# Final RMS norm, second token half: moving part of the column sums earlier on TensorE, and building the diagonal of inverse RMS values with per-partition scalars

A Trainium2 kernel in raw Bass, reviewed for correctness before it was run.

## The reference

~~~python
import math
import jax, jax.numpy as jnp
from jax import lax
import numpy as np
D_MODEL = 1024
BATCH = 1
SEQ = 512
DEPTH = 2
N_MIXERS = 2
D_FF = 2816
EPS = 1e-6
A_HEADS = 4
A_DK = 128
A_DV = 256
A_QK = A_HEADS * A_DK
A_V = A_HEADS * A_DV
A_CONV = 4
A_CHUNK = 64
A_PROJ = 2 * A_QK + 2 * A_V + 2 * A_HEADS
B_HEADS = 4
B_DH = 128
B_DV = 2 * B_DH
B_QK = B_HEADS * 2 * B_DH
B_V = B_HEADS * B_DV
B_PROJ = 2 * B_QK + B_V
ROPE_THETA = 500000.0
ROPE_DIM = B_DH // 4
Q_BLOCK = 128
N_A = (DEPTH + 1) // 2
N_B = DEPTH // 2
kernel_name = "hybrid_mlstm_diffattn_macaron_adaln"
def rmsnorm(x, g):
    x32 = x.astype(jnp.float32)
    y = x32 * lax.rsqrt(jnp.mean(x32 * x32, -1, keepdims=True) + EPS)
    return (y * g.astype(jnp.float32)).astype(x.dtype)
def modulate(x, g, shift, scale):
    return rmsnorm(x, g) * (1.0 + scale[:, None, :]) + shift[:, None, :]
def swiglu(h, w13, w2):
    gate, up = jnp.split(h @ w13, 2, axis=-1)
    return (jax.nn.silu(gate) * up) @ w2
def rope_partial(x, cos, sin):
    half = ROPE_DIM // 2
    c = cos[:, :, None, None, :]
    s = sin[:, :, None, None, :]
    x1 = x[..., :half]
    x2 = x[..., half:ROPE_DIM]
    return jnp.concatenate([x1 * c - x2 * s, x2 * c + x1 * s, x[..., ROPE_DIM:]], axis=-1)
def mlstm_cell(q, k, v, log_i, log_f):
    nb, H, S, dk = q.shape
    dv = v.shape[-1]
    L = A_CHUNK
    nc = S // L
    def to_chunks(t):
        return jnp.moveaxis(t.reshape(nb, H, nc, L, *t.shape[3:]), 2, 0)
    xs = tuple(to_chunks(t) for t in (q, k, v, log_i, log_f))
    causal = jnp.tril(jnp.ones((L, L), dtype=bool))
    def step(carry, inp):
        C, n, m = carry
        qc, kc, vc, ic, fc = inp
        b = jnp.cumsum(fc, axis=-1)
        a = b + m[..., None]
        dlog = jnp.where(causal, b[..., :, None] - b[..., None, :] + ic[..., None, :], -jnp.inf)
        m_t = jnp.maximum(a, dlog.max(-1))
        dw = jnp.exp(dlog - m_t[..., None])
        inter = jnp.exp(a - m_t)
        s = jnp.einsum('bhtd,bhsd->bhts', qc, kc) * dw
        num = inter[..., None] * jnp.einsum('bhtd,bhvd->bhtv', qc, C) + jnp.einsum('bhts,bhsv->bhtv', s, vc)
        den = inter * jnp.einsum('bhtd,bhd->bht', qc, n) + s.sum(-1)
        h = num / jnp.maximum(jnp.abs(den), jnp.exp(-m_t))[..., None]
        b_last = b[..., -1]
        wlog = b_last[..., None] - b + ic
        m_new = jnp.maximum(b_last + m, wlog.max(-1))
        decay = jnp.exp(b_last + m - m_new)
        w = jnp.exp(wlog - m_new[..., None])
        C_new = decay[..., None, None] * C + jnp.einsum('bhs,bhsv,bhsd->bhvd', w, vc, kc)
        n_new = decay[..., None] * n + jnp.einsum('bhs,bhsd->bhd', w, kc)
        return (C_new, n_new, m_new), h
    init = (jnp.zeros((nb, H, dv, dk), jnp.float32),
            jnp.zeros((nb, H, dk), jnp.float32),
            jnp.zeros((nb, H), jnp.float32))
    _, hs = lax.scan(step, init, xs)
    return jnp.moveaxis(hs, 0, 2).reshape(nb, H, S, dv)
def mlstm_mixer(h, w_in, conv_w, conv_b, b_if, norm_g, w_out):
    nb, S, _ = h.shape
    p = h @ w_in
    qk, v, o, gates = jnp.split(p, [2 * A_QK, 2 * A_QK + A_V, 2 * A_QK + 2 * A_V], axis=-1)
    qk = lax.conv_general_dilated(qk, conv_w[:, None, :], window_strides=(1,),
                                  padding=[(A_CONV - 1, 0)],
                                  dimension_numbers=('NWC', 'WIO', 'NWC'),
                                  feature_group_count=2 * A_QK) + conv_b
    qk = jax.nn.silu(qk)
    q, k = jnp.split(qk, 2, axis=-1)
    def heads(t, d):
        return t.reshape(nb, S, A_HEADS, d).transpose(0, 2, 1, 3).astype(jnp.float32)
    q = heads(q, A_DK)
    k = heads(k, A_DK) * (A_DK ** -0.5)
    v = heads(v, A_DV)
    gates = (gates + b_if).astype(jnp.float32).transpose(0, 2, 1)
    log_i = gates[:, :A_HEADS]
    log_f = jax.nn.log_sigmoid(gates[:, A_HEADS:])
    hh = mlstm_cell(q, k, v, log_i, log_f).transpose(0, 2, 1, 3)
    hh = hh * lax.rsqrt(jnp.mean(hh * hh, -1, keepdims=True) + EPS)
    hh = hh.reshape(nb, S, A_V) * norm_g.astype(jnp.float32)
    y = (jax.nn.sigmoid(o.astype(jnp.float32)) * hh).astype(h.dtype)
    return y @ w_out
def diff_attn_mixer(h, cos, sin, w_in, lam, norm_g, w_out, lam_init):
    nb, S, _ = h.shape
    p = h @ w_in
    q, k, v = jnp.split(p, [B_QK, 2 * B_QK], axis=-1)
    q = rope_partial(q.reshape(nb, S, B_HEADS, 2, B_DH).astype(jnp.float32), cos, sin) * (B_DH ** -0.5)
    k = rope_partial(k.reshape(nb, S, B_HEADS, 2, B_DH).astype(jnp.float32), cos, sin)
    v = v.reshape(nb, S, B_HEADS, B_DV).astype(jnp.float32).transpose(0, 2, 1, 3)
    lf = lam.astype(jnp.float32)
    lam_full = jnp.exp(jnp.sum(lf[0] * lf[1])) - jnp.exp(jnp.sum(lf[2] * lf[3])) + lam_init
    q = q.transpose(0, 2, 3, 1, 4)
    k = k.transpose(0, 2, 3, 1, 4)
    n_blk = S // Q_BLOCK
    qb = jnp.moveaxis(q.reshape(nb, B_HEADS, 2, n_blk, Q_BLOCK, B_DH), 3, 0)
    k_idx = jnp.arange(S)
    def block(args):
        qblk, bi = args
        q_idx = bi * Q_BLOCK + jnp.arange(Q_BLOCK)
        s = jnp.einsum('bhcqd,bhckd->bhcqk', qblk, k)
        s = jnp.where(k_idx[None, :] <= q_idx[:, None], s, -jnp.inf)
        pr = jax.nn.softmax(s, axis=-1)
        a = pr[:, :, 0] - lam_full * pr[:, :, 1]
        return jnp.einsum('bhqk,bhkd->bhqd', a, v)
    o = lax.map(block, (qb, jnp.arange(n_blk)))
    o = jnp.moveaxis(o, 0, 2).reshape(nb, B_HEADS, S, B_DV).transpose(0, 2, 1, 3)
    o = o * lax.rsqrt(jnp.mean(o * o, -1, keepdims=True) + EPS) * norm_g.astype(jnp.float32) * (1.0 - lam_init)
    return o.reshape(nb, S, B_V).astype(h.dtype) @ w_out
def setup_inputs(seed: int = 0) -> dict:
    key = jax.random.key(seed)
    ks = jax.random.split(key, 24)
    f32 = jnp.float32
    def nrm(k, shape, scale):
        return jax.random.normal(k, shape, f32) * scale
    x = nrm(ks[0], (BATCH, SEQ, D_MODEL), 1.0)
    c = nrm(ks[1], (BATCH, D_MODEL), 1.0)
    offs = jax.random.randint(ks[2], (BATCH, 1), 0, 1024, dtype=jnp.int32)
    positions = (offs + jnp.arange(SEQ, dtype=jnp.int32)[None, :]).astype(jnp.int32)
    ada_w = nrm(ks[3], (DEPTH, D_MODEL, 9 * D_MODEL), 0.3 * D_MODEL ** -0.5)
    ada_base = jnp.zeros((DEPTH, 3, 3, D_MODEL), f32).at[:, :, 2, :].set(1.0)
    ada_b = (ada_base + nrm(ks[4], (DEPTH, 3, 3, D_MODEL), 0.02)).reshape(DEPTH, 9 * D_MODEL)
    norm_g = 1.0 + nrm(ks[5], (DEPTH, 3, D_MODEL), 0.02)
    ffn_w13 = nrm(ks[6], (DEPTH, 2, D_MODEL, 2 * D_FF), D_MODEL ** -0.5)
    ffn_w2 = nrm(ks[7], (DEPTH, 2, D_FF, D_MODEL), D_FF ** -0.5)
    a_w_in = nrm(ks[8], (N_A, D_MODEL, A_PROJ), D_MODEL ** -0.5)
    a_conv_w = nrm(ks[9], (N_A, A_CONV, 2 * A_QK), A_CONV ** -0.5)
    a_conv_b = nrm(ks[10], (N_A, 2 * A_QK), 0.02)
    i_bias = nrm(ks[11], (N_A, A_HEADS), 0.1)
    f_bias = jnp.linspace(3.0, 6.0, A_HEADS, dtype=f32)[None, :] + nrm(ks[12], (N_A, A_HEADS), 0.1)
    a_b_if = jnp.concatenate([i_bias, f_bias], axis=-1)
    a_norm_g = 1.0 + nrm(ks[13], (N_A, A_V), 0.02)
    a_w_out = nrm(ks[14], (N_A, A_V, D_MODEL), A_V ** -0.5)
    b_w_in = nrm(ks[15], (N_B, D_MODEL, B_PROJ), D_MODEL ** -0.5)
    b_lam = nrm(ks[16], (N_B, 4, B_DH), 0.1)
    b_norm_g = 1.0 + nrm(ks[17], (N_B, B_DV), 0.02)
    b_w_out = nrm(ks[18], (N_B, B_V, D_MODEL), B_V ** -0.5)
    final_g = 1.0 + nrm(ks[19], (D_MODEL,), 0.02)
    return {"x": x, "c": c, "positions": positions, "ada_w": ada_w, "ada_b": ada_b,
            "norm_g": norm_g, "ffn_w13": ffn_w13, "ffn_w2": ffn_w2,
            "a_w_in": a_w_in, "a_conv_w": a_conv_w, "a_conv_b": a_conv_b, "a_b_if": a_b_if,
            "a_norm_g": a_norm_g, "a_w_out": a_w_out,
            "b_w_in": b_w_in, "b_lam": b_lam, "b_norm_g": b_norm_g, "b_w_out": b_w_out,
            "final_g": final_g}
def reference(x, c, positions, ada_w, ada_b, norm_g, ffn_w13, ffn_w2,
              a_w_in, a_conv_w, a_conv_b, a_b_if, a_norm_g, a_w_out,
              b_w_in, b_lam, b_norm_g, b_w_out, final_g):
    inv_freq = ROPE_THETA ** (-jnp.arange(0, ROPE_DIM, 2, dtype=jnp.float32) / ROPE_DIM)
    ang = positions.astype(jnp.float32)[..., None] * inv_freq
    cos, sin = jnp.cos(ang), jnp.sin(ang)
    cond = jax.nn.silu(c)
    for i in range(DEPTH):
        ada = (cond @ ada_w[i] + ada_b[i]).reshape(-1, 3, 3, D_MODEL)
        h = modulate(x, norm_g[i, 0], ada[:, 0, 0], ada[:, 0, 1])
        x = x + 0.5 * ada[:, 0, 2, None, :] * swiglu(h, ffn_w13[i, 0], ffn_w2[i, 0])
        h = modulate(x, norm_g[i, 1], ada[:, 1, 0], ada[:, 1, 1])
        j = i // N_MIXERS
        if i % N_MIXERS == 0:
            y = mlstm_mixer(h, a_w_in[j], a_conv_w[j], a_conv_b[j], a_b_if[j], a_norm_g[j], a_w_out[j])
        else:
            lam_init = 0.8 - 0.6 * math.exp(-0.3 * i)
            y = diff_attn_mixer(h, cos, sin, b_w_in[j], b_lam[j], b_norm_g[j], b_w_out[j], lam_init)
        x = x + ada[:, 1, 2, None, :] * y
        h = modulate(x, norm_g[i, 2], ada[:, 2, 0], ada[:, 2, 1])
        x = x + 0.5 * ada[:, 2, 2, None, :] * swiglu(h, ffn_w13[i, 1], ffn_w2[i, 1])
    return rmsnorm(x, final_g)
_drawn_inputs = setup_inputs
def setup_inputs(seed=0):
    import zlib
    import numpy as np
    out = dict(_drawn_inputs(seed))
    spreads = {}
    factors = {'a_conv_b': 8.0, 'a_norm_g': 12.773, 'b_norm_g': 23.937, 'final_g': 7.907}
    for name, (base, spread) in spreads.items():
        noise = np.random.default_rng([zlib.crc32(name.encode()), seed]).standard_normal(out[name].shape)
        drawn = base * np.exp(spread * noise) if base else spread * noise
        out[name] = __import__('jax').numpy.asarray(drawn.astype(out[name].dtype))
    for name, factor in factors.items():
        out[name] = (out[name] * factor).astype(out[name].dtype)
    return out
~~~

## The kernel before

This version passed the check below.

Parts that the change does not touch are left out, as marked.

~~~python
import math
from contextlib import ExitStack
import numpy as np
import concourse.bass as bass
from concourse import mybir
F32 = mybir.dt.float32
F32R = mybir.dt.float32r
I32 = mybir.dt.int32
ALU = mybir.AluOpType
ACT = mybir.ActivationFunctionType
AX = mybir.AxisListType
P = 128
D = 1024
S = 512
FF = 2816
KT = D // P
FT = FF // P
ST = S // P
HEADS = 4
DK = 128
DV = 256
TAPS = 4
EPS = 1e-6
LAYERS = 2
SUBS = 3 * LAYERS
ROPE_DIM = DK // 4
HALF = ROPE_DIM // 2
ROPE_THETA = 500000.0
LAM_INIT = 0.8 - 0.6 * math.exp(-0.3 * 1)
MASKED = -1e30
SLOTS = 4
RAWS = 2
# ... lines 33 to 36 left out
UNITS_A = 8 + 1 + 8 + 8 + 8
UNITS_B = 16 + 8 + 8
PLAIN = (8, 4, 4, 4)
FAST = tuple(FT - n for n in PLAIN)
FAST_SLOTS = 4
UNITS = tuple(2 * n + FAST_SLOTS * m + NW2 for n, m in zip(PLAIN, FAST))
U_F0 = 0
U_A = U_F0 + UNITS[0]
U_F1 = U_A + UNITS_A
U_F2 = U_F1 + UNITS[1]
U_B = U_F2 + UNITS[2]
U_F3 = U_B + UNITS_B
U_FFN = (U_F0, U_F1, U_F2, U_F3)
U_FAST = tuple(u + 2 * n for u, n in zip(U_FFN, PLAIN))
W_FFN = tuple(u + FAST_SLOTS * m for u, m in zip(U_FAST, FAST))
FAST_BEFORE = tuple(sum(FAST[:p]) for p in range(4))
HALF_BEFORE = tuple(n // 2 for n in FAST_BEFORE)
# ... lines 54 to 58 left out
T_A = more_uses(T_F0, *[PLAIN[0] // 2] * 4)
T_A_OUT = more_uses(T_A, 8, 8, 8, 8)
T_F1 = more_uses(T_A_OUT, 2, 2, 3, 3)
T_F2 = more_uses(T_F1, *[PLAIN[1] // 2] * 4)
T_B = more_uses(T_F2, *[PLAIN[2] // 2] * 4)
T_B_OUT = more_uses(T_B, 10, 10, 18, 18)
T_F3 = more_uses(T_B_OUT, 2, 2, 3, 3)
T_FFN = (T_F0, T_F1, T_F2, T_F3)
O_F0 = (0, 0)
O_A = more_uses(O_F0, 5, 4)
O_A_OUT = more_uses(O_A, HEADS, HEADS)
O_F1 = more_uses(O_A_OUT, 1, 1)
O_F2 = more_uses(O_F1, 5, 4)
O_B = more_uses(O_F2, 5, 4)
O_B_OUT = more_uses(O_B, 2 * HEADS, 2 * HEADS)
O_F3 = more_uses(O_B_OUT, 1, 1)
O_FFN = (O_F0, O_F1, O_F2, O_F3)
N_FFN = (0, 2, 3, 5)
SQUARES = (KT + 1, KT + 4, KT + 1, KT + 1, KT + 4, KT + 1)
SQ_BASE = tuple(sum(SQUARES[:r]) for r in range(SUBS))
ADD_BASE = tuple(SQ_BASE[r] + r for r in range(SUBS))
Q_F0 = 0
Q_A = Q_F0 + KT
Q_A_OUT = Q_A + 2 * KT
Q_F1 = Q_A_OUT + KT
Q_F2 = Q_F1 + 2 * KT
Q_B = Q_F2 + 2 * KT
Q_B_OUT = Q_B + 2 * KT
Q_F3 = Q_B_OUT + KT
Q_RESULT = Q_F3 + 2 * KT
Q_IN = (Q_F0, Q_A, Q_F1, Q_F2, Q_B, Q_F3, Q_RESULT)
HALVES = tuple(SQ_BASE[r] - KT * r for r in range(SUBS))
QK_TILE = tuple(8 * (r % 4 // 2) + 2 * (r // 4) + r % 2 for r in range(16))
H2 = S // 2
LATE_MIXER = (2, 3, 5, 6)
SLICES = 9 * LAYERS
EARLY = 2
POOL_SHIFTS = (4, 5, 6, 7)
PLAIN_SLICES = (2, 3)
LATE_SLICES = ((4, 9), (9, 14), (14, 18))
MOST = 5
COLS = {}
# ... lines 101 to 105 left out
N_COLS = _n
TWO_PI = 2.0 * math.pi
# ... lines 108 to 115 left out
def build_trunk(nc, x_rows, c_row, cols, gate_bias, rope_rows, positions, ada, w13, w2, wa, wb, out):
    ctx = ExitStack()
    with ctx:
        def sem(name):
            return ctx.enter_context(nc.semaphore(name))
# ... lines 121 to 200 left out
        x_copy = nc.dram_tensor("x_copy", (P, KT, S), F32, kind="Internal").ap()
# ... lines 202 to 207 left out
        row_copy = nc.dram_tensor("row_copy", (2, HEADS, S), F32, kind="Internal").ap()
        WT_OFF = (0, 512, 896, 1152)
# ... lines 210 to 224 left out
        acc = ctx.enter_context(nc.psum_tensor("acc", [P, 4, S], F32))
        outp = ctx.enter_context(nc.psum_tensor("outp", [P, 2, S], F32))
        stats = ctx.enter_context(nc.psum_tensor("stats", [P, 2, S], F32))
# ... lines 228 to 343 left out
        OPENING, EVEN = (0, 0, 2, 5, 8), (0, 2, 4, 6, 8)
# ... lines 345 to 387 left out
        def _(sp):
            def load_unit(u, src, n=1024, after=None):
                base, more = u
                if 2 <= base < 4:
# ... lines 392 to 409 left out
            def load13(p, n, more=0):
                load_unit((U_FFN[p] + n, 4 * more), w13[p * N13 + n + 4 * more])
            def load2(p, m, o, more=0, after=None):
                n, k0 = W2_SPLIT[m] * P, W2_START[m] * P
                load_unit((W_FFN[p] + 4 * o + m, 4 * more), w2[p * KT + o + more][:, k0:k0 + n], n, after)
            def ffn_fast(p):
# ... lines 416 to 459 left out
                if p == 2:
                    sp.wait_ge(product_made, FAST_BEFORE[p] + FAST[p])
                    sp.dma_start(pos_i[:, :], positions.broadcast_to([ROPE_DIM, S])).then_inc(pos_loaded, 16)
                if p == 3:
                    with sp.Fori(0, KT - 1) as o:
# ... lines 465 to 484 left out
            sp.wait_ge(av_done, HEADS)
            sp.dma_start(cond[:, :], c_row.broadcast_to([P, D])).then_inc(c_loaded, 16)
            ffn_fast(1)
            ffn_fast(2)
# ... lines 489 to 492 left out
            for half in range(2):
                for k, n in ((0, 4), (4, 2), (6, 2)):
                    sp.wait_ge(src_ready, Q_IN[SUBS] + 8 * half + k + n)
                    sp.dma_start(out[k:k + n, :, tok(half)].rearrange("k p s -> p k s"),
                                 x[:, k:k + n, tok(half)]).then_inc(stored, 16)
            sp.wait_ge(stored, 16 * 6)
        @block.gpsimd
        def _(pool):
            pool.memset(ident[:, :], 0.0).then_inc(pool_step, 1)
            pool.memset(mask_st[:, :], 0.0).then_inc(pool_step, 1)
            pool.memset(mask_ts[:, :], 0.0).then_inc(pool_step, 1)
            pool.memset(ones[:, :], 1.0).then_inc(pool_consts, 1)
            pool.memset(eps[:, :], EPS).then_inc(pool_consts, 1)
            pool.wait_ge(pool_step, 3)
# ... lines 507 to 524 left out
            def spread_row(n, row, dst, ready, loaded):
                pool.wait_ge(ready, 1)
                pool.dma_start(row_copy[n], rows[:, row, :]).then_inc(row_stored, 16)
                pool.wait_ge(row_stored, 16 * (n + 1))
                pool.dma_start(dst[:, :, :], row_copy[n].unsqueeze(0).broadcast_to([P, HEADS, S])).then_inc(loaded, 16)
            spread_row(0, 4, neg_m, m_rows_ready, neg_m_loaded)
            spread_row(1, 6, exp_m, em_row_ready, exp_m_loaded)
# ... lines 532 to 539 left out
        def _(pe):
            def three(bank, a_hi, a_lo, b_hi, b_lo, start, stop, onto=False):
                pe.matmul(bank, a_hi, b_hi, start=start, stop=False, skip_group_check=onto)
                pe.matmul(bank, a_hi, b_lo, start=False, stop=False, skip_group_check=onto)
# ... lines 544 to 582 left out
                            if half == 0 and n and s == 2 and k == 3:
                                norm_sum(n, 1)
            def out_product(U, T, q, s, k, early=()):
                pe.wait_ge(act_lo_ready, q + k + 1)
                if k == 0:
                    pe.wait_ge(lo_ready, U + s + 1)
                    take_acc(T, s)
                y = early[k] if k < len(early) else (h_hi[:, k, :], h_lo[:, k, :])
                last = three(acc[:, s, :], *block_of((U + s) % SLOTS, k), *y, k == 0, k == KT - 1)
                if k == KT - 1:
                    last.then_inc(unit_done, 1)
            def out_first_group(U, T, q, before, first):
                for s, k in [(s, k) for k in range(first, KT - 2) for s in range(4)] + \
                            [(s, k) for s in range(4) for k in range(KT - 2, KT)]:
                    if (k, s) in before:
                        before[k, s]()
                    out_product(U, T, q, s, k)
            def v_half(U, T, first):
                for m in range(4):
                    u = U + m
                    s = u % SLOTS
                    pe.wait_ge(lo_ready, u + 1)
                    for tt in range(ST):
                        if m == 0:
                            take_acc(T, first + tt)
                        for k in (2 * m, 2 * m + 1):
                            last = v_product(acc[:, tt, :], tt, k, s)
                        if m == 3 and tt < ST - 1:
                            last.then_inc(v_tile_done, 1)
                    last.then_inc(unit_done, 1)
            def v_product(bank, tt, k, s):
                t, n = slice(tt * P, tt * P + P), k % 2 * 512
                return three(bank, h_hi[:, k, t], h_lo[:, k, t], w_hi[s][:, n:n + 512],
                             w_lo[s][:, n:n + 512], k == 0, k == KT - 1)
            def norm_sum(n, half):
                r = n - 1
                pe.wait_ge(sq_added, ADD_BASE[r] + 1 + (KT if half == 0 else SQUARES[r]))
                pe.matmul(mean_bank(half), ones[:, :], sumsq[:, tok(half)], start=True, stop=True)\
                  .then_inc(stat_done, 1)
            def final_norm_sum():
                r = SUBS - 1
                pe.wait_ge(sq_added, ADD_BASE[r] + KT)
                pe.wait_ge(sq_done, SQ_BASE[r] + SQUARES[r])
                for j in range(2):
                    c = slice(H2 + j * P, H2 + j * P + P)
                    pe.matmul(stat[:, H2 + j:H2 + j + 1], sumsq[:, c], ones[:, 0:1], start=True, stop=False)
                    last = pe.matmul(stat[:, H2 + j:H2 + j + 1], sq[:, c], ones[:, 0:1], start=False, stop=True)
                last.then_inc(stat_done, 1)
                pe.wait_ge(rstd_ready, 2 * SUBS + 2)
                pe.matmul(aux[:, 0:H2], ones[:, :], rstd[:, tok(1)], start=True, stop=True).then_inc(rstd_spread, 1)
            def opening_group():
                def product(s, k):
                    if k == 0:
                        pe.wait_ge(lo_ready, s + 1)
                        pe.wait_ge(x_kept_act, s + 1)
                    pe.wait_ge(act_lo_ready, k + 1)
                    last = three(acc[:, s, :], *block_of(s, k), h_hi[:, k, :], h_lo[:, k, :], k == 0, k == KT - 1)
                    if k == KT - 1:
                        last.then_inc(unit_done, 1)
                def add_zeros(s, n, alone=False):
                    for i in range(n):
                        pe.matmul(acc[:, s, :], zero[:, 0:P], zero[:, :], start=alone and i == 0,
                                  stop=alone and i == n - 1)
                pe.wait_ge(zero_ready, 1)
                pe.wait_ge(x_kept_act, 2)
                add_zeros(1, 8, alone=True)
                product(0, 0)
                product(1, 0)
                add_zeros(0, 6)
                product(2, 0)
                add_zeros(0, 3)
                for s in range(3):
                    product(s, 1)
                for k in range(2):
                    product(3, k)
                for k in range(2, KT):
                    for s in range(4):
                        product(s, k)
                    if k == 2:
                        add_zeros(0, 3)
            def seven_products(p, j, more=0):
                B, F, T = U_FAST[p] + FAST_SLOTS * j, FAST_BEFORE[p], T_FFN[p]
                gate, up = fast_banks(j)
                first = 3 * (F + j) + 3 * more
                def lows(n):
                    pe.wait_ge(lo_ready, B + n + 1 + FAST_SLOTS * more)
# ... lines 669 to 689 left out
                if j < 2:
                    for bank in (gate[:, 0, 0:H2], up[:, 0, 0:H2]):
                        pe.matmul(bank, w_hi[B % SLOTS][:, 0:P], h_hi[:, 0, 0:H2], start=True, stop=True)
                term(gate[:, 1, 0:H2], 0, 0, *block_of_h(0, 0), True).then_inc(tap_ready, 1)
                term(up[:, 1, 0:H2], 0, 1, *factor(T3, 2), True).then_inc(unit_done, 1)
                lows(1)
                pe.wait_ge(tap_done, first + 1)
                term(gate[:, 1, 0:H2], 1, 1, *factor(T2, 3), False).then_inc(tap_ready, 1)
                term(gate[:, 0, 0:H2], 1, 0, *block_of_h(1, 0), False).then_inc(unit_done, 1)
                lows(2)
                pe.wait_ge(tap_done, first + 2)
                term(gate[:, 1, 0:H2], 2, 1, *factor(T1, 1), False).then_inc(tap_ready, 1)
                term(up[:, 0, 0:H2], 2, 0, *factor(T4, 4), False).then_inc(unit_done, 1)
                lows(3)
                pe.wait_ge(tap_done, first + 3)
                term(gate[:, 1, 0:H2], 3, 0, *block_of_h(1, 1), False).then_inc(unit_done, 1)
            def ffn(p):
                U, T, W = U_FFN[p], T_FFN[p], W_FFN[p]
                if p == 0:
                    opening_group()
                else:
                    first_group(U, T, N_FFN[p])
                for i in range(PLAIN[p] // 2 - 1):
                    for k in range(4):
                        pe.wait_ge(acc_free[k], T[k] + 1 + i)
                        unit(U + 4 + k + 4 * i, 0, acc[:, k, :])
                seven_products(p, 0)
                seven_products(p, 1)
                with pe.Fori(0, FAST[p] // 2 - 1) as i:
                    seven_products(p, 2, 2 * i)
                    seven_products(p, 3, 2 * i)
                def out_tile(j, bank, t, use, more=0, hold=False, between=lambda m: None):
                    pe.wait_ge(out_free[bank], O_FFN[p][bank] + 1 + use + more)
                    for m in range(4):
                        base = W + 4 * j + m
                        pe.wait_ge(lo_ready, base + 1 + 8 * more)
                        pe.wait_ge(g_lo_ready, FT * p + W2_START[m] + W2_SPLIT[m])
                        for b in range(W2_SPLIT[m]):
                            kt = W2_START[m] + b
                            last = three(outp[:, bank, t], *block_of(base % SLOTS, b),
                                         g_hi[:, kt, t], g_lo[:, kt, t], kt == 0, kt == FT - 1)
                        if not hold:
                            last.then_inc(unit_done, 1)
                        elif m == 3:
                            last.then_inc(half_done, 1)
                        between(m)
                whole = slice(0, S)
                with pe.Fori(0, KT // 2 - 1) as i:
                    out_tile(0, 0, whole, 0, i)
                    out_tile(1, 1, whole, 0, i)
                out_tile(KT - 2, 0, whole, KT // 2 - 1)
                out_tile(KT - 1, 1, tok(0), KT // 2 - 1, hold=True)
                n = N_FFN[p] + 1
                def norm_first_half(m):
                    if m == 0:
                        norm_sum(n, 0)
                out_tile(KT - 1, 0, tok(1), KT // 2, between=norm_first_half)
                if p == 3:
                    final_norm_sum()
            def out_projection(U, T, O, n, early=()):
                for half in range(2):
                    t = tok(half)
                    for s in range(4, 8):
                        if half and s < 6:
                            pe.wait_ge(out_free[s - 4], O[s - 4] + 1)
                            bank = outp[:, s - 4, t]
                        else:
                            take_acc(T, s + 4 * half)
                            bank = acc[:, s % 4, t]
                        pe.wait_ge(lo_ready, U + s + 1)
                        for k in range(KT):
                            if half and s == 4 and k == 5:
                                norm_sum(n, 0)
                            y = [y[:, t] for y in early[k]] if k < len(early) else (h_hi[:, k, t], h_lo[:, k, t])
                            last = three(bank, *block_of((U + s) % SLOTS, k), *y, k == 0, k == KT - 1)
                        last.then_inc(unit_done if half else half_done, 1)
            def mixer_a():
                U, T = U_A, T_A
                def gate_unit():
                    pe.wait_ge(lo_ready, U + 9)
                    for k in range(KT):
                        both = block_of((U + 8) % SLOTS, k)[0]
                        pe.matmul(aux[:, :], both, h_hi[:, k, :], start=k == 0, stop=False)
                        last = pe.matmul(aux[:, :], both, h_lo[:, k, :], start=False, stop=k == KT - 1)
                    last.then_inc(unit_done, 1)
                first_group(U, T, 1)
                for s in range(4, 8):
                    take_acc(T, s)
                    unit(U + s, 0, acc[:, s % 4, :])
                gate_unit()
                v_half(U + 9, T, 8)
                pe.wait_ge(m_rows_ready, 1)
                for j in range(ST):
                    last = pe.transpose(stat[:, 4 * j:4 * j + 4], rows[:, 2, j * P:(j + 1) * P],
                                        ident[0:HEADS, 0:HEADS])
                last.then_inc(u_turned, 1)
# ... lines 786 to 792 left out
                def scores(h):
                    for j in range(ST):
                        take_acc(T, 16 + 4 * h + j)
                        pe.matmul(acc[:, j, 0:S - j * P], a_qk[:, 4 + h, j * P:(j + 1) * P],
                                  a_qk[:, h, j * P:S], start=True, stop=True).then_inc(st_done, 1)
                def mix(h, between=()):
                    if h:
# ... lines 800 to 870 left out
            def mixer_b():
                U, T = U_B, T_B
# ... lines 873 to 962 left out
            pe.wait_ge(lam_mul_ready, 1)
            pe.matmul(aux[:, 0:2], ones[:, :], lam_mul[:, :], start=True, stop=True).then_inc(lam_sum_done, 1)
            def turn_x(k, j):
                last = pe.transpose(acc[:, k % 4, j * P:(j + 1) * P], x_tok[:, j, k * P:(k + 1) * P], ident[:, :])
# ... lines 967 to 973 left out
            for k in range(4, KT):
                pe.wait_ge(x_kept_dve, k - 3)
                for j in range(ST):
                    turn_x(k, j)
            pe.wait_ge(rstd_ready, 2)
            pe.matmul(aux[:, :], ones[:, :], rstd[:, :], start=True, stop=True).then_inc(rstd_spread, 2)
            ffn(0)
            mixer_a()
# ... lines 982 to 986 left out
        def _(act):
            def high_part(base, more=0, n=1024):
# ... lines 989 to 996 left out
                act.activation(w_hi[base % SLOTS][:, 0:n], src[:, 0:n], ACT.Copy).then_inc(hi_ready, 1)
            def split_high(q, k, t=slice(0, S), bias=None, dst=None):
                act.wait_ge(src_ready, q + 1)
                if bias is None:
                    ins = act.activation(h_hi[:, k, t] if dst is None else dst, buf[k % 2][:, t], ACT.Copy)
                else:
                    ins = act.activation(h_hi[:, k, t], modulated_home(q, k)[:, t], ACT.Identity,
                                         bias=bias[:, k:k + 1])
                ins.then_inc(act_hi_ready, 1)
            def root(n, half):
                act.wait_ge(stat_done, 2 * (n - 1) + half + 1)
                act.activation(rstd[:, tok(half)], mean_bank(half), ACT.Sqrt, bias=eps[:, 0:1], scale=1.0 / D)\
                   .then_inc(std_ready, 1)
            def norm(n, U, last_square, mixer=False):
                root(n, 0)
                high_part(U)
# ... lines 1013 to 1025 left out
                for k in range(KT):
                    split_high(Q_IN[n] + KT + k, k, tok(1), ada_v[:, 3 * n, :])
            def square(r, i, xs, t=slice(0, S), more=0):
                act.wait_ge(sq_added, ADD_BASE[r] + i + 1 + more)
                act.activation(sq[:, t], xs, ACT.Square).then_inc(sq_done, 1)
            def gate_of(p, f):
                u, j, F = U_FFN[p] + 2 * f, f % 2, FT * p + f
# ... lines 1033 to 1040 left out
            def fast_pairs(p):
# ... lines 1042 to 1061 left out
                def tap(j, n):
                    gate, up = fast_banks(j)
                    dst = (gate[:, 0, 0:H2], up[:, 0, 0:H2], up[:, 1, H2:S])[n]
                    act.wait_ge(tap_ready, 3 * (F + j) + n + 1)
                    act.activation(dst, gate[:, 1, 0:H2], ACT.Copy).then_inc(tap_done, 1)
                def keep_shared(j):
                    act.wait_ge(unit_done, B + FAST_SLOTS * j + 1)
                    if j >= 2:
                        act.wait_ge(product_made, F + j - 1)
                    act.activation(shared[j % 2][:, :], fast_banks(j)[1][:, 1, 0:H2], ACT.Copy).then_inc(shared_kept, 1)
                def fast_gate(j):
                    act.wait_ge(unit_done, B + FAST_SLOTS * (j + 1))
# ... lines 1074 to 1079 left out
                U = U_FFN[p] + 2 * c
# ... lines 1081 to 1165 left out
            def mixer_a():
                U, T = U_A, T_A
# ... lines 1168 to 1178 left out
                def o_gate(t):
                    act.wait_ge(unit_done, U + 17 + t + 1)
                    act.activation(a_o[:, t, :], stat[:, :], ACT.Tanh, scale=0.5).then_inc(a_o_ready, 1)
                def decays(h):
                    act.wait_ge(diag_ready, h + 1)
                    if h >= 2:
                        act.wait_ge(av_done, h - 1)
                    for j in range(ST):
# ... lines 1187 to 1190 left out
                        if j < ST - 1:
                            ins = act.activation(a_wt[h % 2][:, o + P:o + S - j * P],
                                                 neg_m[:, h, (j + 1) * P:S], ACT.Exp, bias=u)
                    ins.then_inc(decay_ready, 1)
                def head_square(h):
                    for d in range(2):
# ... lines 1197 to 1259 left out
            def mixer_b():
                U, T = U_B, T_B
# ... lines 1262 to 1349 left out
                return out_projection(U + 24, T_B_OUT, O_B_OUT, 4)
            act.dma_start(cond[:, :], c_row.broadcast_to([P, D])).then_inc(c_loaded, 16)
            act.dma_start(gbias[:, :], gate_bias).then_inc(small_loaded, 16)
            act.dma_start(rope_row[:, :], rope_rows).then_inc(small_loaded, 16)
# ... lines 1354 to 1425 left out
            final_scale(KT - 1)
            act.wait_ge(stat_done, 2 * SUBS)
            act.activation(std_col[:, 0:2], stat[:, H2:H2 + 2], ACT.Sqrt, bias=eps[:, 0:1], scale=1.0 / D)\
               .then_inc(std_ready, 1)
        @block.vector
        def _(dve):
            chain = [0]
            def link(ins):
                chain[0] += 1
                ins.then_inc(dve_step, 1)
                dve.wait_ge(dve_step, chain[0])
            def colv(name, k, n=1):
                return col[:, COLS[name] + k:COLS[name] + k + n]
            def low_part(base, more=0, n=1024):
                dve.wait_ge(hi_ready, base + more + 1)
                s = base % SLOTS
                dve.tensor_tensor(w_lo[s][:, 0:n], raw[base % RAWS][:, 0:n],
                                  w_hi[s][:, 0:n].bitcast(F32), ALU.subtract).then_inc(lo_ready, 1)
            def lows(q, bias, make, t=slice(0, S)):
                def low(k):
                    dve.wait_ge(act_hi_ready, q + k + 1)
# ... lines 1447 to 1461 left out
            def inverse_rms(n, half):
                dve.wait_ge(std_ready, 2 * n + half + 1)
                dve.reciprocal(rstd[:, tok(half)], rstd[:, tok(half)]).then_inc(rstd_ready, 1)
            def norm(n, U, update=None, add=None, mixer=False):
                dve.wait_ge(ada_ready, 3 * n + 2 - EARLY)
                dve.scalar_tensor_tensor(out=scale_col[:, :], in0=ada_v[:, 3 * n + 1, :], scalar=1.0,
# ... lines 1468 to 1485 left out
                def modulated(k, half):
                    if k == 0:
                        dve.wait_ge(rstd_ready, 2 * n + half + 1)
                    if mixer and half == 0:
                        between(k)
# ... lines 1491 to 1509 left out
            def prepare_residual(r, factor):
                dve.wait_ge(ada_ready, 3 * r + 3 - EARLY)
                dve.tensor_scalar(gate_col[:, :], ada_v[:, 3 * r + 2, :], factor, None, ALU.mult)\
                   .then_inc(gate_ready, 1)
                dve.memset(sumsq[:, :], 0.0).then_inc(sq_added, 1)
                dve.wait_ge(gate_ready, r + 1)
            def residual(r, i, o, bank, free, t=slice(0, S), more=0, dyn=None, unit=None):
                take_residual(o, bank, free, t, dyn)
                if unit is not None:
                    low_part(*unit)
                add_square(r, i, t, more)
            def take_residual(o, bank, free, t, dyn=None):
                xs = x[:, o, t] if dyn is None else x[:, bass.ds(dyn, 1), :].rearrange("p a s -> p (a s)")
                g = gate_col[:, o:o + 1] if dyn is None else gate_col[:, bass.ds(dyn, 1)]
                dve.scalar_tensor_tensor(out=xs, in0=bank, scalar=g, in1=xs, op0=ALU.mult, op1=ALU.add)\
                   .then_inc(free, 1)
            def add_square(r, i, t, more=0):
                dve.wait_ge(sq_done, SQ_BASE[r] + i + 1 + more)
                dve.wait_ge(sq_added, ADD_BASE[r] + i + 1 + more)
                dve.tensor_tensor(sumsq[:, t], sumsq[:, t], sq[:, t], ALU.add).then_inc(sq_added, 1)
            def ada_tile(src, by, total, done):
                dve.tensor_tensor_reduce(out=src, in0=src, in1=by, scale=1.0, scalar=0.0,
# ... lines 1532 to 1566 left out
            def fast_pairs(p):
                B, W, F, c = U_FAST[p], W_FFN[p], FAST_BEFORE[p], PLAIN[p] - 4
                U = U_FFN[p] + 2 * c
# ... lines 1570 to 1579 left out
                def right_low(i):
# ... lines 1581 to 1586 left out
                    else:
                        ins = dve.tensor_tensor(t_lo[t][:, :, :], right_sum(t), hi, ALU.subtract)
                    ins.then_inc(t_lo_ready, 1)
                def left_sum(j, n):
                    if j == FAST[p]:
# ... lines 1592 to 1672 left out
            def ffn(p):
# ... lines 1674 to 1690 left out
                W = W_FFN[p]
# ... lines 1692 to 1754 left out
            def mixer_a():
                U, T = U_A, T_A
# ... lines 1757 to 1762 left out
                for t in range(8):
# ... lines 1764 to 1769 left out
                    for back in range(1, TAPS):
# ... lines 1771 to 1773 left out
                        if back < TAPS - 1:
                            link(ins)
                    ins.then_inc(acc_free[t % 4], 1)
                    if t == 4:
                        gate_low()
# ... lines 1779 to 1783 left out
                R = [rows[:, n, :] for n in range(8)]
# ... lines 1785 to 1794 left out
                chain[0] += 1
                dve.tensor_scalar(R[4], R[2], 0.0, None, ALU.min).then_inc(dve_step, 1)
                chain[0] += 1
                dve.scalar_tensor_tensor(out=R[3], in0=R[2], scalar=-1.0, in1=R[2],
# ... lines 1799 to 1809 left out
                dve.wait_ge(u_turned, 1)
                dve.tensor_copy(u_col[:, :], stat[:, 0:ST * HEADS]).then_inc(u_col_ready, 1)
                def diagonal(h):
                    dve.wait_ge(neg_m_loaded, 16)
# ... lines 1814 to 1819 left out
                def weights(h):
# ... lines 1821 to 1827 left out
                    for j in range(1, ST):
# ... lines 1829 to 1835 left out
                        if j < ST - 1:
                            link(ins)
                    ins.then_inc(weights_summed, 1)
                def divisor(h):
                    dve.wait_ge(den_done, h + 1)
# ... lines 1841 to 1844 left out
                    dve.wait_ge(dve_step, chain[0])
                    dve.tensor_tensor(rstd[:, :], aux[:, :], rstd[:, :], ALU.max).then_inc(den_read, 1)
                    dve.wait_ge(den_read, h + 1)
                    link(dve.reciprocal(sq[:, :], rstd[:, :]))
# ... lines 1849 to 1947 left out
            def trig_reduce(step):
                A, B = trig_a[:, :], trig_b[:, :]
# ... lines 1950 to 1955 left out
            def trig_arguments():
                C, Sn, A, B = b_cos[:, :], b_sin[:, :], trig_a[:, :], trig_b[:, :]
                link(dve.tensor_scalar(A, A, math.pi * (1 - 2.0 ** -22), -math.pi * (1 - 2.0 ** -22),
                                       ALU.min, ALU.max))
                dve.tensor_scalar(Sn, A, rope_row[:, 1:2], None, ALU.mult).then_inc(trig_arg, 1)
                link(dve.scalar_tensor_tensor(out=B, in0=A, scalar=-1.0, in1=A, op0=ALU.mult, op1=ALU.min))
                dve.tensor_scalar(C, B, math.pi / 2, None, ALU.add).then_inc(trig_arg, 1)
            def mixer_b():
                U, T = U_B, T_B
                dve.wait_ge(lam_exp_ready, 1)
                link(dve.tensor_tensor(neg_lam[:, :], lam_exp[:, 1:2], lam_exp[:, 0:1], ALU.subtract))
                dve.tensor_scalar(neg_lam[:, :], neg_lam[:, :], LAM_INIT, None, ALU.subtract).then_inc(lam_ready, 1)
                dve.wait_ge(trig_ready, 2)
                dve.tensor_scalar(bg_col[:, :], colv("b_norm_g", 0, 2), 1.0 - LAM_INIT, None, ALU.mult)\
# ... lines 1970 to 1989 left out
                def combine(n):
                    h, i = divmod(n, ST)
                    N = (i + 1) * P
# ... lines 1993 to 2085 left out
            link(dve.memset(sumsq[:, :], 0.0))
            dve.tensor_copy(zero[:, :], sumsq[:, :]).then_inc(zero_ready, 1)
            dve.wait_ge(col_loaded, 16)
            lam = COLS["lam"]
# ... lines 2090 to 2101 left out
            dve.tensor_tensor(rstd[:, :].rearrange("p (j k) -> p j k", k=P),
                              ident[:, :].unsqueeze(1).broadcast_to([P, ST, P]),
                              inv_col[:, :].unsqueeze(2).broadcast_to([P, ST, P]), ALU.mult)\
               .then_inc(rstd_ready, 2)
            dve.wait_ge(x_kept_dve, 4)
            dve.wait_ge(cond_ready, 1)
# ... lines 2108 to 2118 left out
                    dve.wait_ge(x_kept_act, k - 3)
                if k:
                    dve.wait_ge(full_ready, k)
                dve.scalar_tensor_tensor(out=stat[:, :], in0=x[:, k, :], scalar=scale_col[:, k:k + 1],
                                         in1=aux[:, :], op0=ALU.mult, op1=ALU.mult).then_inc(src_ready, 1)
            def first_low(k):
                dve.wait_ge(act_hi_ready, k + 1)
                dve.tensor_tensor(h_lo[:, k, :], mod[:, k, :], h_hi[:, k, :].bitcast(F32), ALU.subtract)\
                   .then_inc(act_lo_ready, 1)
            first_scale(0)
            first_shift(0)
            first_modulated(0)
            first_low(0)
            first_scale(1)
            first_shift(1)
            for k in range(1, KT):
                first_modulated(k)
                if k + 1 < KT:
                    first_scale(k + 1)
                first_low(k)
                if k + 1 < KT:
                    first_shift(k + 1)
            for j in range(2):
                dve.memset(outp[:, j, 0:1], 0.0).then_inc(out_free[j], 1)
            norm(1, U_A, *ffn(0))
            norm(2, U_F1, *mixer_a(), mixer=True)
            norm(3, U_F2, *ffn(1))
            norm(4, U_B, *ffn(2))
            norm(5, U_F3, *mixer_b(), mixer=True)
            update, add = ffn(3)
            inverse_rms(SUBS, 0)
            dve.wait_ge(rstd_ready, 2 * SUBS + 1)
            for k in range(KT):
                dve.scalar_tensor_tensor(out=x[:, k, tok(0)], in0=x[:, k, tok(0)],
                                         scalar=colv("final_g", k), in1=rstd[:, tok(0)],
                                         op0=ALU.mult, op1=ALU.mult).then_inc(src_ready, 1)
            update()
            dve.wait_ge(std_ready, 2 * SUBS + 2)
            link(dve.reciprocal(inv_col[:, 0:2], std_col[:, 0:2]))
            dve.tensor_tensor(rstd[:, tok(1)].rearrange("p (j k) -> p j k", k=P),
                              ident[:, :].unsqueeze(1).broadcast_to([P, 2, P]),
                              inv_col[:, 0:2].unsqueeze(2).broadcast_to([P, 2, P]), ALU.mult)\
               .then_inc(rstd_ready, 1)
            dve.wait_ge(rstd_spread, 3)
            dve.wait_ge(final_scaled, KT)
            for k, n in ((0, 4), (4, 2), (6, 2)):
                dve.tensor_tensor(x[:, k:k + n, tok(1)], x[:, k:k + n, tok(1)],
                                  aux[:, 0:H2].unsqueeze(1).broadcast_to([P, n, H2]), ALU.mult)\
                   .then_inc(src_ready, n)
def tiles(w):
    n = w.shape[1] // P
    return w.reshape(KT, P, n, P).transpose(2, 1, 0, 3).reshape(n, P, KT * P)
def v_units(w):
    return w.reshape(4, 2, P, 2, 512).transpose(3, 0, 2, 1, 4).reshape(8, P, 1024)
def columns(v):
    return v.reshape(-1, P).T
def kernel(**inputs):
    import concourse.bacc as bacc
    from concourse.bass_utils import run_bass_kernel_spmd
    a = {k: np.asarray(v) for k, v in inputs.items()}
    gates = np.zeros((D, P), np.float32)
    w_in = a["a_w_in"][0]
    gates[:, 0:HEADS] = w_in[:, 3072:3072 + HEADS]
    gates[:, 32:32 + HEADS] = w_in[:, 3072 + HEADS:3080]
    wb_in = a["b_w_in"][0]
    qk, v = tiles(wb_in[:, 0:2048])[list(QK_TILE)], v_units(wb_in[:, 2048:3072])
    cols = np.concatenate([
        columns(a["ada_b"]), columns(a["norm_g"]), columns(a["final_g"]),
        a["a_conv_w"][0].reshape(TAPS, 8, P).transpose(2, 1, 0).reshape(P, 32),
        columns(a["a_conv_b"][0]), columns(a["a_norm_g"][0]), columns(a["b_norm_g"][0]),
        a["b_lam"][0].T], axis=1)
    inv_freq = (ROPE_THETA ** (-np.arange(0, ROPE_DIM, 2, dtype=np.float64) / ROPE_DIM)).astype(np.float32)
    rope_rows = np.stack([np.concatenate([inv_freq, inv_freq]),
                          np.repeat(np.array([-1.0, 1.0], np.float32), HALF)], axis=1)
    arrays = {
        "x_rows": a["x"][0].reshape(ST, P, D).transpose(1, 0, 2),
        "c_row": a["c"],
        "cols": cols,
        "gate_bias": a["a_b_if"][0].reshape(2, HEADS).T,
        "rope_rows": rope_rows,
        "positions": a["positions"],
        "ada": a["ada_w"].reshape(LAYERS, D, 9, KT, P).transpose(0, 2, 3, 4, 1).reshape(SLICES * KT, P, D),
# ... lines 2201 to 2208 left out
    aps = [nc.dram_tensor(k, v.shape, mybir.dt.from_np(v.dtype), kind="ExternalInput").ap()
           for k, v in arrays.items()]
    out = nc.dram_tensor("out", (KT, P, S), F32, kind="ExternalOutput").ap()
# ... lines 2212 to 2215 left out
~~~

## The change

The change shortens the tail after the last feed-forward tile. The sums over the first seven feature tiles' squares are issued between weight units of the last output tile, so only the last tile's squares remain to be added once they are ready. The diagonal matrix of inverse RMS values is then built by two `tensor_scalar` products of `ident` with one column of `inv_col` each, in place of one broadcast `tensor_tensor`.

~~~diff
--- before.py
+++ after.py
@@ -618,16 +618,18 @@
                 r = n - 1
                 pe.wait_ge(sq_added, ADD_BASE[r] + 1 + (KT if half == 0 else SQUARES[r]))
                 pe.matmul(mean_bank(half), ones[:, :], sumsq[:, tok(half)], start=True, stop=True)\
                   .then_inc(stat_done, 1)
+            def seven_tiles_sum():
+                pe.wait_ge(sq_added, ADD_BASE[SUBS - 1] + KT)
+                for j in range(2):
+                    pe.matmul(stat[:, H2 + j:H2 + j + 1], sumsq[:, H2 + j * P:H2 + j * P + P], ones[:, 0:1],
+                              start=True, stop=False, skip_group_check=True)
             def final_norm_sum():
-                r = SUBS - 1
-                pe.wait_ge(sq_added, ADD_BASE[r] + KT)
-                pe.wait_ge(sq_done, SQ_BASE[r] + SQUARES[r])
+                pe.wait_ge(sq_done, SQ_BASE[SUBS - 1] + SQUARES[SUBS - 1])
                 for j in range(2):
-                    c = slice(H2 + j * P, H2 + j * P + P)
-                    pe.matmul(stat[:, H2 + j:H2 + j + 1], sumsq[:, c], ones[:, 0:1], start=True, stop=False)
-                    last = pe.matmul(stat[:, H2 + j:H2 + j + 1], sq[:, c], ones[:, 0:1], start=False, stop=True)
+                    last = pe.matmul(stat[:, H2 + j:H2 + j + 1], sq[:, H2 + j * P:H2 + j * P + P], ones[:, 0:1],
+                                     start=False, stop=True, skip_group_check=True)
                 last.then_inc(stat_done, 1)
                 pe.wait_ge(rstd_ready, 2 * SUBS + 2)
                 pe.matmul(aux[:, 0:H2], ones[:, :], rstd[:, tok(1)], start=True, stop=True).then_inc(rstd_spread, 1)
             def opening_group():
@@ -742,8 +744,10 @@
                 n = N_FFN[p] + 1
                 def norm_first_half(m):
                     if m == 0:
                         norm_sum(n, 0)
+                    if p == 3 and m == 2:
+                        seven_tiles_sum()
                 out_tile(KT - 1, 0, tok(1), KT // 2, between=norm_first_half)
                 if p == 3:
                     final_norm_sum()
             def out_projection(U, T, O, n, early=()):
@@ -2154,12 +2158,12 @@
                                          op0=ALU.mult, op1=ALU.mult).then_inc(src_ready, 1)
             update()
             dve.wait_ge(std_ready, 2 * SUBS + 2)
             link(dve.reciprocal(inv_col[:, 0:2], std_col[:, 0:2]))
-            dve.tensor_tensor(rstd[:, tok(1)].rearrange("p (j k) -> p j k", k=P),
-                              ident[:, :].unsqueeze(1).broadcast_to([P, 2, P]),
-                              inv_col[:, 0:2].unsqueeze(2).broadcast_to([P, 2, P]), ALU.mult)\
-               .then_inc(rstd_ready, 1)
+            for j in range(2):
+                ins = dve.tensor_scalar(rstd[:, H2 + j * P:H2 + j * P + P], ident[:, :], inv_col[:, j:j + 1], None,
+                                        ALU.mult)
+            ins.then_inc(rstd_ready, 1)
             dve.wait_ge(rstd_spread, 3)
             dve.wait_ge(final_scaled, KT)
             for k, n in ((0, 4), (4, 2), (6, 2)):
                 dve.tensor_tensor(x[:, k:k + n, tok(1)], x[:, k:k + n, tok(1)],
~~~

## The check

The check is the build for the chip, then a run in the instruction-level simulator with its race detector on. The run must end, and the outputs must be finite and agree with the reference within bounds. The ways it can end:

A. it passes
B. a data race: two accesses to the same memory (SBUF, PSUM or DRAM) that nothing orders, a PSUM bank conflict among them
C. a semaphore race: a wait that different increments can meet, or an increment or clear that is not ordered with a wait and can change what the wait sees
D. deadlock or hang: instructions wait on each other for ever, whether the build finds the cycle, the simulator stops, or the run times out
E. NaN or inf turns up in an output or on the way
F. wrong values: finite, but they differ from the reference by more than the check allows
G. a read of memory that was never written or still holds another tile's data, or an access out of bounds
H. the build refuses the kernel: no space, an operand or instruction that the hardware rules do not allow, or a check of the builder such as low-precision accumulation
I. the chip stops the program with an error

## The review, before the run

**Accumulation in the `stat` bank (highest risk).** The two sums go to `stat[:, H2:H2 + 1]` and `stat[:, H2 + 1:H2 + 2]`. `stats` is `[P, 2, S]` in F32, so one row of 512 floats is 2 KiB, exactly one bank. Both columns therefore lie in the same bank. Each product has 128 output partitions, so all four quadrants are written.

The old order was: start j=0, add j=0, start j=1, add j=1. Each group closed before the next opened, so a bank-wide clear by the second start did no harm.

The new order is: start j=0, start j=1 (both in `seven_tiles_sum`), then add j=0, add j=1 (in `final_norm_sum`). The Trainium skill's PSUM page says that a matmul with the start flag clears the written-bits of the whole 2 KiB bank in the quadrants it writes, and leaves the data.

Traced step by step:
- Start j=0 clears the bank's bits, writes the seven-tile sum to column 256 and sets that bit.
- Start j=1 clears the bank's bits again, column 256 included, then writes column 257 and sets only that bit.
- In `final_norm_sum`, j=0 runs with `start=False` and finds a clear bit at column 256. It overwrites the seven-tile sum with the last tile's sum.
- j=1 finds its bit set and adds correctly.

Nothing rewrites column 256 in between. The only PE work there is unit m=3 of the last `out_tile`, which goes to `outp`. `skip_group_check=True` on all four products disables the check that concerns such groups, so that check should not stop it.

**Size of the error.** For tokens 256..383 the mean square covers 128 of 1024 features, about one eighth. The inverse RMS is then about √8 ≈ 2.8 times too large. A quarter of the output rows is wrong by that factor but finite. Tokens 384..511 and the first half are right.

**Same bank, ACT read.** `root(SUBS, 0)` reads `mean_bank(0)`, whose definition is not shown. If that is `stat[:, 0:H2]`, the early products write other columns of a bank that ACT may still be reading. The old wait on `sq_done` probably ordered the two; the new `sq_added` wait does not. The bytes are disjoint. Units m=1 and m=2 of the output tile lie between the two on PE, so an overlap in time is unlikely. This is the second suspicion.

**`sumsq`.** `ADD_BASE[5] + KT` means the memset plus seven adds, so tiles 0..6 are in. The eighth add belongs to tile 7's first half and touches `tok(0)`, while the early products read `tok(1)`. Safe.

**Waits and hangs.** `norm_sum(6, 0)` at m=0 already waited for `ADD_BASE[5] + 1 + KT`, so the early wait is met at once. The `sq_done` wait for all nine squares still follows the last output product. `stat_done` still rises once from the final group, so the wait for `2 * SUBS` holds.

**`sq`.** It is read only after all nine squares are done, as before.

**Diagonal.** `rstd[:, H2 + j * P:H2 + j * P + P]`, written as `ident` times `inv_col[:, j:j + 1]`, covers the same 256 columns with the same values. `link(dve.reciprocal(...))` orders the pointer scalar's read. Only the second product increments `rstd_ready`, by 1, so the total stays `2 * SUBS + 2`. DVE is in order, and `decays` on ACT already signals only its last instruction in the same way.

**Build.** `skip_group_check` is already an argument in `three`. Operand shapes are unchanged: 128×128 against 128×1. No new memory is allocated.

The place that deserves the least trust is the pair of `start=True` products in `seven_tiles_sum`.

A 5%, B 8%, C 1%, D 1%, E 1%, F 80%, G 1%, H 3%, I 0%

Forecast: F

## The result

The version gave wrong values.

~~~text
output 0 (1, 512, 1024): relative error 1.058e+00 (under 2e-2 is asked for); farthest at (0, 297, 318): 114.70301055908203 for 35.94956588745117
~~~

## The repair

A later version passed the same check. Against the failing version:

~~~diff
--- before.py
+++ after.py
@@ -617,19 +617,19 @@
             def norm_sum(n, half):
                 r = n - 1
                 pe.wait_ge(sq_added, ADD_BASE[r] + 1 + (KT if half == 0 else SQUARES[r]))
                 pe.matmul(mean_bank(half), ones[:, :], sumsq[:, tok(half)], start=True, stop=True)\
                   .then_inc(stat_done, 1)
             def seven_tiles_sum():
                 pe.wait_ge(sq_added, ADD_BASE[SUBS - 1] + KT)
                 for j in range(2):
                     pe.matmul(stat[:, H2 + j:H2 + j + 1], sumsq[:, H2 + j * P:H2 + j * P + P], ones[:, 0:1],
-                              start=True, stop=False, skip_group_check=True)
+                              start=j == 0, stop=False, skip_group_check=True)
             def final_norm_sum():
                 pe.wait_ge(sq_done, SQ_BASE[SUBS - 1] + SQUARES[SUBS - 1])
                 for j in range(2):
                     last = pe.matmul(stat[:, H2 + j:H2 + j + 1], sq[:, H2 + j * P:H2 + j * P + P], ones[:, 0:1],
                                      start=False, stop=True, skip_group_check=True)
                 last.then_inc(stat_done, 1)
                 pe.wait_ge(rstd_ready, 2 * SUBS + 2)
                 pe.matmul(aux[:, 0:H2], ones[:, :], rstd[:, tok(1)], start=True, stop=True).then_inc(rstd_spread, 1)
             def opening_group():
~~~

## Why

The fault is the pair of starting products in `seven_tiles_sum`:

`pe.matmul(stat[:, H2 + j:H2 + j + 1], ..., start=True, stop=False, skip_group_check=True)`

For j = 0 and j = 1 the outputs are columns 256 and 257 of `stat`. `stats` is `[P, 2, S]` in F32, and 512 floats are 2 KiB; with `stat` as one row of it (its definition is not printed), both columns share one bank. Each product writes all 128 partitions. Both accumulations are now open in that bank at once.

The Trainium skill's page on PSUM says that a starting matmul clears the written-bits over the whole bank in the quadrants it writes, without clearing the data. The order of events is then:

1. j = 0 starts: the bank's bits are cleared, column 256 receives the sum over seven tiles, and its bit is set.
2. j = 1 starts: the bank's bits are cleared again, column 256 included. Column 257 receives its sum and its bit is set.
3. In `final_norm_sum`, j = 0 runs with `start=False`. The bit of column 256 is clear, so the last tile's sum replaces the seven-tile sum.
4. j = 1 finds its bit set and adds as meant.

In the version before, the order was start 0, finish 0, start 1, finish 1. The second start cleared a bit that nothing used afterwards.

Column 256 serves tokens 256 to 383. Their mean square counts 128 of 1024 features, so the inverse RMS is too large. With equal shares the factor is √8 ≈ 2.83.

The message names token 297, inside that range, with 114.703 for 35.950, a factor of 3.19. That corresponds to a last tile holding 1/10.2 of that token's squares, close to the even share of 1/8. If the relative error is a ratio of root-sum-squares and the rows have about equal size, a quarter of the rows wrong by f gives 0.5·(f − 1), which is 1.058 for f ≈ 3.1. The metric's definition is not shown, so this is only a consistency check.

The repair changes one operand: `start=j == 0`. The first product still clears the bank and sets column 256. The second has `start=False`, finds the bit of column 257 cleared by the first, and overwrites, so stale data does not enter. Both bits are then set, and both products of `final_norm_sum` add. This cures the arithmetic. `skip_group_check=True` was in the failing version and stays in the passing one, so the repair does not work by silencing a check.

The rest of the change is not at fault. The early call at `m == 2`, the earlier `sq_added` wait, and the two `tensor_scalar` products that build the diagonal all remain in the version that passed.

Besides the overall relative error the message gives only the farthest element, so that tokens 384 to 511 were right follows from the code and not from the printout. It is not shown whether the build would have refused the faulty order without `skip_group_check=True`. `mean_bank` is not printed, so whether ACT reads the same bank near these products cannot be settled. The passing run reported no race there.

## On a chip

Yes: the Trainium skill's PSUM page reports the same bit clearing as measured on trn2, where one group's start makes another open group overwrite its partial sum and no error is raised. A chip would be expected to give the same finite wrong rows; no chip run is shown.

## The review in hindsight

The review was right, in letter and in cause. The deciding step was placing both columns in one bank by size ("512 floats is 2 KiB, exactly one bank") and then following the written-bits through the new order of four products instead of trusting that different columns are independent. It also noted why the old order had been harmless and that `skip_group_check=True` disables the check that concerns such groups.

Its prediction that tokens 256..383 would be too large by about 2.8 fits the reported token 297 and the factor of 3.19. The small difference would come from its assumption that all eight tiles hold equal shares of the squares, which it used only as an estimate.

The second suspicion, a clash with ACT's read of the same bank, did not appear: the repaired version keeps that order and passed with the race detector on. The review gave it 8% and said that the definition of `mean_bank` was not printed, which was a fair weight.

## What to carry to other kernels

When an accumulation is split so that part of it runs earlier, list the matmuls in their new order for each PSUM bank and quadrant, and look for a start that falls between another group's start and its last add. Disjoint columns do not protect a group, because a start clears the written-bits of the whole 2 KiB bank in the quadrants it writes. For groups that must be open together in one bank, one way is to start only the first matmul issued there and let the others overwrite their cleared columns; check then that this first matmul writes every quadrant the others use, that the groups' columns are disjoint, and that no other matmul writes those columns or starts in that bank in between. Treat a new `skip_group_check=True` as a place to do this trace by hand.
